# A change to a kernel

A Trainium2 kernel in raw Bass. Each change is traced through the code before it is run; then its result is given, and at the end why.

## The inputs

From the reference program:

~~~python
D_MODEL = 1024
BATCH = 1
SEQ = 2048
DEPTH = 1
GRID_W = 64
CTX_LEN = 256
MIX_W = D_MODEL
HEAD_DIM = 64
GDN_W = MIX_W // 2
HGRN_W = MIX_W - GDN_W
GDN_HEADS = GDN_W // HEAD_DIM
HGRN_HEADS = HGRN_W // HEAD_DIM
CONV_W = 3
CHUNK = 64
D_FF = 4 * D_MODEL
N_MOD = 6
EPS = 1e-6
LB_FLOOR = 1e-30
IN_SIZES = (3 * GDN_W, GDN_W, 4 * GDN_HEADS, HGRN_W, HGRN_W, HGRN_W, HGRN_W, HGRN_W)
N_IN = 4 * GDN_W + 4 * GDN_HEADS + 5 * HGRN_W
kernel_name = 'hybrid_gdn_hgrn2_prefix_dit'
_drawn_inputs = setup_inputs
def setup_inputs(seed: int = 0) -> dict:
    key = jax.random.key(seed)
    ks = jax.random.split(key, 20)
    nrm = lambda k, shape, s: jax.random.normal(k, shape, jnp.float32) * s
    x = nrm(ks[0], (BATCH, SEQ, D_MODEL), 1.0)
    c = nrm(ks[1], (BATCH, D_MODEL), 1.0)
    ctx = nrm(ks[2], (BATCH, CTX_LEN, D_MODEL), 1.0)
    c_ctx = nrm(ks[3], (D_MODEL,), 1.0)
    w_mod = nrm(ks[4], (DEPTH, D_MODEL, N_MOD * D_MODEL), D_MODEL ** -0.5)
    b_mod = nrm(ks[5], (DEPTH, N_MOD * D_MODEL), 0.02)
    norm1_g = 1.0 + nrm(ks[6], (DEPTH, D_MODEL), 0.05)
    norm2_g = 1.0 + nrm(ks[7], (DEPTH, D_MODEL), 0.05)
    w_in = nrm(ks[8], (DEPTH, D_MODEL, N_IN), D_MODEL ** -0.5)
    conv_w = nrm(ks[9], (DEPTH, CONV_W, 3 * GDN_W), CONV_W ** -0.5)
    a_log = jnp.log(jax.random.uniform(ks[10], (DEPTH, 2, GDN_HEADS), jnp.float32, 1.0, 16.0))
    dt_bias = jnp.log(jnp.expm1(jax.random.uniform(ks[11], (DEPTH, 2, GDN_HEADS), jnp.float32, 1e-3, 1e-1)))
    gdn_norm_g = 1.0 + nrm(ks[12], (DEPTH, HEAD_DIM), 0.05)
    hgrn_norm_g = 1.0 + nrm(ks[13], (DEPTH, HEAD_DIM), 0.05)
    lb_logits = nrm(ks[14], (DEPTH, 2, HGRN_W), 0.5)
    w_out = nrm(ks[15], (DEPTH, MIX_W, D_MODEL), MIX_W ** -0.5)
    w_mlp1 = nrm(ks[16], (DEPTH, D_MODEL, D_FF), D_MODEL ** -0.5)
    w_mlp2 = nrm(ks[17], (DEPTH, D_FF, D_MODEL), D_FF ** -0.5)
    final_g = 1.0 + nrm(ks[18], (D_MODEL,), 0.05)
    return {'x': x, 'c': c, 'ctx': ctx, 'c_ctx': c_ctx, 'w_mod': w_mod, 'b_mod': b_mod,
            'norm1_g': norm1_g, 'norm2_g': norm2_g, 'w_in': w_in, 'conv_w': conv_w,
            'a_log': a_log, 'dt_bias': dt_bias, 'gdn_norm_g': gdn_norm_g, 'hgrn_norm_g': hgrn_norm_g,
            'lb_logits': lb_logits, 'w_out': w_out, 'w_mlp1': w_mlp1, 'w_mlp2': w_mlp2, 'final_g': final_g}
def setup_inputs(seed=0):
    import zlib
    import numpy as np
    out = dict(_drawn_inputs(seed))
    spreads = {}
    factors = {'ctx': 6.992, 'c_ctx': 5.646, 'gdn_norm_g': 3.738, 'hgrn_norm_g': 4.815}
    for name, (base, spread) in spreads.items():
        noise = np.random.default_rng([zlib.crc32(name.encode()), seed]).standard_normal(out[name].shape)
        drawn = base * np.exp(spread * noise) if base else spread * noise
        out[name] = __import__('jax').numpy.asarray(drawn.astype(out[name].dtype))
    for name, factor in factors.items():
        out[name] = (out[name] * factor).astype(out[name].dtype)
    return out
~~~

## The kernel

This version passes the check below. Parts that the changes do not touch are left out, as marked.

~~~python
from contextlib import ExitStack
import numpy as np
import concourse.bass as bass
from concourse import mybir
from concourse.alu_op_type import AluOpType as ALU
F32 = mybir.dt.float32
F32R = mybir.dt.float32r
I32 = mybir.dt.int32
ACT = mybir.ActivationFunctionType
AX_X = mybir.AxisListType.X
ds = bass.ds
P = 128
D = 1024
KT = D // P
SEQ, CTX = 2048, 256
TOK = CTX + SEQ
HD = 64
HEADS = 8
PAIRS = HEADS // 2
GRID_W = 64
ROWS = SEQ // GRID_W
CH = 64
NCH = TOK // CH
CCH = CTX // CH
# ... lines 25 to 29 left out
TB = 512
NB = SEQ // TB
EPS = 1e-6
LB_FLOOR = 1e-30
V_BMOD, V_G1, V_G2, V_GF, V_CONV, V_LB, V_GDN, V_HGRN, V_END = 0, 48, 56, 64, 72, 108, 116, 117, 118
# ... lines 35 to 74 left out
def phase_front(nc, e):
# ... lines 76 to 79 left out
    with ExitStack() as ctx:
        def sb(n, s, dt=F32):
            return ctx.enter_context(nc.sbuf_tensor(n, s, dt))
        def sem(n):
            return ctx.enter_context(nc.semaphore("n_" + n))
# ... lines 85 to 93 left out
        pt = ctx.enter_context(nc.psum_tensor("n_pt", [P, 3, 512], F32))
# ... lines 95 to 105 left out
        stored = [sem("st%d" % i) for i in range(3)]
        c_turned, sc_ready, r_turned, cols_ready = sem("c_turned"), sem("sc"), sem("r_turned"), sem("cols")
# ... lines 108 to 112 left out
        turned, copied, u_ready, hi_ready, lo_ready = sem("turned"), sem("copied"), sem("u"), sem("hi"), sem("lo")
# ... lines 114 to 119 left out
        with nc.Block() as block:
            @block.sync
            def _(sp):
# ... lines 123 to 138 left out
                def store(b):
                    for j in range(2):
                        sp.wait_ge(copied, 8 * b + 4 * j + 4)
                        g = 8 * b + 4 * j
                        sp.dma_start(e.xT[4 * j:4 * j + 4, :, (b - 1) * TB:b * TB].rearrange("k p t -> p k t"),
                                     xt[:, g % RING:g % RING + 4, :]).then_inc(stored[g // 4 % 3], 16)
# ... lines 145 to 160 left out
                for i in range(3):
                    sp.wait_ge(stored[i], 16 * len([q for q in range(2, 10) if q % 3 == i]))
# ... lines 163 to 171 left out
            def _(pe):
# ... lines 173 to 197 left out
                nc.tensor.transpose(cc[:, C_SC:C_SC + 16], crow[:, :], e.ident[0:16, 0:16]).then_inc(c_turned, 1)
                pe.wait_ge(sc_ready, 1)
                for k in range(KT):
                    products(k)
                    if k == 1:
                        pe.wait_ge(vec_in, 16 * 10)
                        nc.tensor.transpose(cc[:, 0:V_END], rows[0:V_END, :], e.ident[0:V_END, 0:V_END]).then_inc(r_turned, 1)
# ... lines 205 to 221 left out
            def _(act):
# ... lines 223 to 254 left out
                def copy(b, k):
                    g, n = 8 * b + k, BLOCKS[b][0] * P
                    act.wait_ge(turned, g + 1)
                    if g >= RING:
                        act.wait_ge(u_ready, g - RING + 1)
                        q = (g - RING) // 4
                        if q >= 2:
                            act.wait_ge(stored[q % 3], 16 * len([r for r in range(2, q + 1) if r % 3 == q % 3]))
                    nc.scalar.activation(xt[:, g % RING, 0:n], pt[:, g % 3, 0:n], ACT.Copy).then_inc(copied, 1)
# ... lines 264 to 288 left out
            def _(dve):
# ... lines 290 to 292 left out
                dve.tensor_copy(e.cols[:, :], cc[:, 0:V_END]).then_inc(cols_ready, 1)
# ... lines 294 to 341 left out
                def low(b, k):
# ... lines 343 to 346 left out
                    dve.scalar_tensor_tensor(e.h_lo[b][:, k, :], ur[:, g % UR, 0:n], e.mod[:, s0 + k:s0 + k + 1],
                                             e.h_hi[b][:, k, :].bitcast(F32), ALU.add, ALU.subtract).then_inc(lo_ready, 1)
# ... lines 349 to 355 left out
                dve.tensor_tensor(e.mod[:, 0:16], m[:, 0, :], bm, ALU.add).then_inc(chain, 1)
                dve.tensor_tensor(e.mod[:, 48:64], m[:, 1, :], bm, ALU.add).then_inc(chain, 1)
# ... lines 358 to 380 left out
def phase_project(nc, e):
    with ExitStack() as ctx:
        def sb(n, s, dt=F32):
            return ctx.enter_context(nc.sbuf_tensor(n, s, dt))
        def sem(n):
            return ctx.enter_context(nc.semaphore(n))
# ... lines 387 to 459 left out
        with nc.Block() as block:
            @block.sync
            def _(sp):
                sp.wait_ge(w_lo, 1)
                sp.dma_start(raw[:, 0], win[:, :, P:2 * P]).then_inc(w_in[0], 16)
                def load(m):
                    sp.wait_ge(w_lo, m + 2)
                    sp.dma_start(raw[:, (m + 1) % 2], win[:, :, (m + 2) * P:(m + 3) * P]).then_inc(w_in[(m + 1) % 2], 16)
                def store_ab(dst, rows, src, d):
                    dst = dst.rearrange("c h t -> h c t")
                    for q in range(4):
# ... lines 471 to 473 left out
                        sp.dma_start(dst[:, CCH + n * q:CCH + n * (q + 1)], r[:, 0:n]).then_inc(ab_out, 16)
# ... lines 475 to 483 left out
                def store(m):
# ... lines 485 to 487 left out
                    for h in range(2):
# ... lines 489 to 491 left out
                        sp.dma_start(d[:, NCH:NCH + CCH, :], r[:, 0:CCH]).then_inc(y_out[m % 2], 16)
# ... lines 493 to 572 left out
            def _(pool):
                def load(x):
# ... lines 575 to 579 left out
                for x in range(MC * KT):
# ... lines 581 to 589 left out
                    else:
                        nc.gpsimd.tensor_scalar(w, w, sc, None, ALU.mult).then_inc(m_part, 1)
                        pool.wait_ge(m_part, done + 1)
                        nc.gpsimd.tensor_tensor(macc[:, :], macc[:, :], w, ALU.add).then_inc(m_part, 1)
# ... lines 594 to 600 left out
            def _(act):
# ... lines 602 to 607 left out
                nc.scalar.activation(whi[:, 0].rearrange("p k (q r) -> p k q r", q=4),
                                     raw[:, 0, :, 0:AB_W].unsqueeze(2).to_broadcast([P, KT, 4, AB_W]), ACT.Copy).then_inc(w_hi, 1)
# ... lines 610 to 636 left out
                def silu(m, j):
# ... lines 638 to 641 left out
                    if m < QK:
# ... lines 643 to 645 left out
                        nc.scalar.activation(srow[:, at:at + w], y, ACT.Square).then_inc(sq_ready, 1)
# ... lines 647 to 680 left out
                def one_kind(kind, col, has, b):
                    bl = blocks_of(has)
                    n = len(bl)
                    with act.Fori(0, TILES // 2) as i:
                        for u in range(2):
# ... lines 686 to 688 left out
                            def full(j):
# ... lines 690 to 721 left out
            def _(dve):
# ... lines 723 to 736 left out
                dve.tensor_tensor(g, g, m, ALU.add).then_inc(ab_d, 1)
# ... lines 738 to 742 left out
                dve.memset(m[:, 0:AL:CH], 0.0).then_inc(ab_d, 1)
                dve.wait_ge(ab_d, 5)
                dve.tensor_tensor_scan(ab_c, m, g, 0.0, ALU.mult, ALU.add).then_inc(ab_d, 1)
                dve.wait_ge(ab_d, 6)
                dve.memset(m[:, 0:AL:CH], 1.0).then_inc(ab_d, 1)
                dve.memset(m[:, CH - 1:AL:CH], 0.0).then_inc(ab_d, 1)
                dve.wait_ge(ab_d, 8)
                dve.tensor_tensor_scan(g[:, ::-1], m[:, ::-1], g[:, ::-1], 0.0, ALU.mult, ALU.add).then_inc(ab_d, 1)
                def conv(m, j):
# ... lines 752 to 754 left out
                    lo, hi = (1 if j < 2 else 0), (w - 1 if j in (0, 4) else w)
                    dve.wait_ge(begun, s + 1)
                    dve.scalar_tensor_tensor(y[:, at + lo:at + w], pgf[:, c + lo - 1:c + w - 1], tap(m, 0), y[:, at + lo:at + w],
                                             ALU.mult, ALU.add).then_inc(conv_a, 1)
# ... lines 759 to 761 left out
                    dve.scalar_tensor_tensor(y[:, at:at + hi], pgf[:, c + 1:c + 1 + hi], tap(m, 2), y[:, at:at + hi],
                                             ALU.mult, ALU.add).then_inc(group_free, 1)
# ... lines 764 to 789 left out
                def one_kind(kind, col, has, b):
                    with dve.Fori(0, TILES // 2) as i:
                        for u in range(2):
# ... lines 793 to 795 left out
                            if kind in ("hff", "hfb"):
# ... lines 797 to 801 left out
                                dve.tensor_scalar(yrow[u][:, :], yrow[u][:, :], par[:, 0:1], par[:, 1:2], ALU.mult, ALU.add).then_inc(mul_done, 1)
# ... lines 803 to 805 left out
                            if kind == "hq":
                                dve.wait_ge(act_y, i * 8 + (b.acty + 4 * u + 4))
                                for row in (yrow[u], srow):
                                    dve.tensor_scalar(row[:, 0:SEQ], row[:, 0:SEQ], float(HD) ** -0.5, None, ALU.mult).then_inc(mul_done, 1)
# ... lines 810 to 813 left out
                dve.tensor_tensor(e.mod[:, 16:48], modps, e.cols[:, V_BMOD + 16:V_BMOD + 48], ALU.add).then_inc(m_part, 1)
# ... lines 815 to 819 left out
def phase_gdn(nc, e):
    with nc.cleanup_on_exit(), ExitStack() as ctx:
        def sb(n, s, dt=F32):
            return ctx.enter_context(nc.sbuf_tensor(n, s, dt))
        def sem(n):
            return nc.alloc_semaphore(name=n)
# ... lines 826 to 873 left out
        with nc.Block() as block:
            @block.sync
            def _(sp):
                prime(sp, o_out)
                def load_rows(i, n):
                    for g in range(2):
                        v = e.sgam[g][ds(chunks(i, n)[g], 1)].rearrange("c (a h) t -> h c a t", h=2)
                        for h in range(2):
                            sp.dma_start(grow[h * HD:(h + 1) * HD, g:g + 1],
                                         v[h].unsqueeze(0).to_broadcast([HD, 1, PAIRS, CH])).then_inc(grow_in, 16)
# ... lines 884 to 893 left out
                def store(i, m):
                    sp.wait_ge(o_ready, at(i, m, 1, 2))
                    for g in range(2):
                        sp.dma_start(e.so[g][ds(chunks(i, m)[g], 1)].rearrange("c p a d -> (c p) a d"), o[:, g]).then_inc(o_out, 16)
# ... lines 898 to 1161 left out
            def _(pool):
# ... lines 1163 to 1179 left out
                def take_colb(i, n):
                    st = i + n if i is not None else n
                    nc.gpsimd.tensor_copy(colb[:, :, :, :].unsqueeze(2), colq[:, 3:5, ds(st, 1)])
                    nc.gpsimd.tensor_copy(glb[:, :, :].rearrange("p g (o s) -> p o (g s)", o=1),
                                          glq[:, ds(st, 1)].rearrange("p o g w h -> p o (g w h)")).then_inc(colb_ready, 1)
# ... lines 1185 to 1191 left out
                def body(i, n, a, c, pre):
# ... lines 1193 to 1197 left out
                    if a:
                        pool.wait_ge(tt_half, at(i, n, 1, 1))
                        pool.wait_ge(c_ready, at(i, n, 1, 1))
                        nc.gpsimd.tensor_tensor(tt[:, :, :, :], tt[:, :, :, :], c2[:, :, :, :], ALU.add).then_inc(tt_init, 1)
# ... lines 1202 to 1212 left out
            def _(dve):
# ... lines 1214 to 1231 left out
                def body(i, n, a, c, pre):
# ... lines 1233 to 1276 left out
                    def state():
                        dve.wait_ge(kdvn_done, at(i, m, 1, 1))
                        dve.wait_ge(s1_ready, at(i, m, 1, 1))
                        dve.tensor_tensor(heads_first(s), heads_first(s1), pd[:, :, 1], ALU.add).then_inc(s_ready, 1)
                    def output():
# ... lines 1282 to 1284 left out
                        dve.tensor_tensor(o[:, :, :, :], o1[:, :, :, :], pb[:, :, 0], ALU.add).then_inc(o_ready, 1)
# ... lines 1286 to 1309 left out
def phase_hgrn_context(nc, e):
    with ExitStack() as ctx:
        def sb(n, s, dt=F32):
            return ctx.enter_context(nc.sbuf_tensor(n, s, dt))
        def sem(n):
            return ctx.enter_context(nc.semaphore(n))
# ... lines 1316 to 1319 left out
        load, ones_set, scanned, decayed = sem("c_load"), sem("c_ones"), sem("c_scan"), sem("c_dec")
        turned, copied, summed, taken = sem("c_turned"), sem("c_copied"), sem("c_summed"), sem("c_taken")
        vturned, vcopied = sem("c_vturned"), sem("c_vcopied")
        with nc.Block() as block:
            @block.sync
            def _(sp):
                for dst, src in ((f, e.shf), (k, e.shk), (v, e.shv)):
                    sp.dma_start(dst[:, :, :], src[:, :, 0:CTX].rearrange("h p t -> p h t")).then_inc(load, 16)
            @block.vector
            def _(dve):
                dve.memset(sc[:, :, :], 1.0).then_inc(ones_set, 1)
                dve.wait_ge(ones_set, 1)
                dve.wait_ge(load, 48)
# ... lines 1333 to 1353 left out
            def _(pe):
                pe.wait_ge(load, 48)
# ... lines 1356 to 1380 left out
def phase_hgrn_chunks(nc, e):
    with nc.cleanup_on_exit(), ExitStack() as ctx:
        def sb(n, s, dt=F32):
            return ctx.enter_context(nc.sbuf_tensor(n, s, dt))
        def sem(n):
            return nc.alloc_semaphore(name=n)
# ... lines 1387 to 1403 left out
        py = ctx.enter_context(nc.psum_tensor("b_py", [P, PAIRS, C2], F32))
        const_in, go, load_go, warm = sem("b_const"), sem("b_go"), sem("b_load_go"), sem("b_warm")
        f_in, k_in, q_in, v_in = ([[sem(f"b_{n}_in{g}{p}") for p in range(2)] for g in range(2)] for n in "fkqv")
# ... lines 1407 to 1412 left out
        qdr_ready, stored, gt_done = sems("qdr"), sems("st"), sems("gt")
# ... lines 1414 to 1452 left out
        with nc.Block() as block:
            @block.sync
            def _(sp):
                def load(g, i, m):
# ... lines 1457 to 1471 left out
                    lo, hi = slice(0, HD), slice(HD, P)
# ... lines 1473 to 1483 left out
                    sp.dma_start(qb[g][p][lo], pairs(e.shq, tok)).then_inc(q_in[g][p], 16)
                    sp.dma_start(qb[g][p][hi], pairs(e.shqr, rev)).then_inc(q_in[g][p], 16)
                    sp.dma_start(fb[g][p][lo], heads(e.shf, lo, lat)).then_inc(f_in[g][p], 16)
# ... lines 1487 to 1493 left out
                    sp.dma_start(ks[g][p][lo], heads(e.shk, lo, lat)).then_inc(k_in[g][p], 16)
# ... lines 1495 to 1507 left out
            def _(pe):
                lo, hi = slice(0, HD), slice(HD, P)
                def head(g, i, m):
# ... lines 1511 to 1517 left out
                    pe.wait_ge(q_in[g][p], got(i, m, 32))
# ... lines 1519 to 1604 left out
                def warm_up():
                    idle = px[:, :, :, :].rearrange("p x h d -> p x (h d)")[:, 1, 0:3 * P]
                    for _ in range(10):
                        last = nc.tensor.matmul(idle, e.ident, e.cst[:, :, :], start=True, stop=True)
# ... lines 1609 to 1631 left out
            def _(act):
# ... lines 1633 to 1649 left out
                def tail(g, i, m):
# ... lines 1651 to 1653 left out
                    if i is not None or m:
                        act.wait_ge(stored[g], at(i, m, 32, 0))
                    act.dma_start(e.sqd[0:HD, :, ds(tok, C2)], qp[g][p][0:HD]).then_inc(stored[g], 16)
# ... lines 1657 to 1664 left out
                    act.dma_start(e.sqd[HD:P, :, ds(tok, C2)], qdr[g][hi]).then_inc(stored[g], 16)
# ... lines 1666 to 1688 left out
                for g in range(2):
                    act.wait_ge(stored[g], 32 * NP)
# ... lines 1691 to 1747 left out
            def _(dve):
                def attend(g, i, m, l):
# ... lines 1750 to 1755 left out
                    for which, y in ((1, pf[:, g, :, 0:HD // 2]), (0, pb[:, g, :, 0:HD // 2])):
# ... lines 1757 to 1760 left out
                        last = dve.copy_predicated(half(am[g][p][:, :, :], l, which),
                                                   where.unsqueeze(1).to_broadcast([P, HEADS, n, 1 << l]),
# ... lines 1763 to 1788 left out
                def head(g, i, m):
                    p = m % 2
                    dve.wait_ge(q_in[g][m % 2], got(i, m, 32))
                    dve.wait_ge(f_in[g][m % 2], got(i, m, 32))
                    if i is not None or m >= 2:
                        dve.wait_ge(stored[g], at(i, m, 32, -32))
# ... lines 1795 to 1804 left out
                                level(g, i, j, l)
                        if c and l in (1, 3):
                            tail(l // 2, i, j - 1)
                        if pre and l in (4, 5):
                            head(l - 4, i, j + 1)
                steps(dve, first, body)
def phase_hgrn_states(nc, e):
    NS = NC2 + NL2
    with ExitStack() as ctx:
        def sb(n, s, dt=F32):
            return ctx.enter_context(nc.sbuf_tensor("s_" + n, s, dt))
        def sem(n):
            return ctx.enter_context(nc.semaphore("s_" + n))
        st = sb("st", [P, 4, NL2, HD])
        qd = sb("qd", [P, 2, 2, SEQ])
        o, sq = sb("o", [P, 2, SEQ]), sb("sq", [P, SEQ])
        rt, gs = sb("rt", [HEADS, TB]), sb("gs", [P, 1 + NL2, HEADS])
        pick, spread = sb("pick", [P, NB * HEADS]), sb("spread", [HEADS, NB, P])
        yb, gb = sb("yb", [P, 2, SEQ]), sb("gb", [P, 2, SEQ])
# ... lines 1824 to 1830 stand in the diff
            @block.sync
            def _(sp):
                sp.dma_start(pick[:, :], e.consts[:, K_PICK, 0:NB * HEADS]).then_inc(const_in, 16)
                sp.dma_start(spread[:, :, :], e.consts[0:HEADS, K_SPREAD:K_SPREAD + NB, :]).then_inc(const_in, 16)
                for a in range(PAIRS):
                    if a >= 2:
                        sp.wait_ge(full, a - 1)
                    sp.dma_start(qd[:, a % 2], e.sqd[:, 2 * a:2 * a + 2, :]).then_inc(q_in[a % 2], 16)
                    if a >= 2:
                        sp.wait_ge(gated, a - 1)
# ... lines 1841 to 1854 stand in the diff
                eng.tensor_tensor(yb[:, a % 2], yb[:, a % 2], gb[:, a % 2], ALU.mult).then_inc(ready, 1)
            @block.gpsimd
            def _(pool):
                for a in range(PAIRS - 1):
                    gate(pool, a, gated)
            @block.tensor
            def _(pe):
                def outputs(a):
                    pe.wait_ge(q_in[a % 2], 16 * (a // 2 + 1))
                    if a:
                        pe.wait_ge(o_sum, a)
                    pe.wait_ge(ordered, 4 * (a + 1))
                    for c in range(NL2):
                        for x in range(2):
                            last = nc.tensor.matmul(ps[x * HD:x * HD + HD, c * C2:(c + 1) * C2], st[:, (2 * a + x) % 4, c, :],
                                                    qd[:, a % 2, x, c * C2:(c + 1) * C2], start=True, stop=True)
                    last.then_inc(full, 1)
                def sums(a):
                    pe.wait_ge(squared, a + 1)
                    if a:
                        pe.wait_ge(root, a)
                    for b in range(NB):
                        last = nc.tensor.matmul(pn[:, :], pick[:, b * HEADS:(b + 1) * HEADS], sq[:, b * TB:(b + 1) * TB],
                                                start=(b == 0), stop=(b == NB - 1))
                    last.then_inc(normed, 1)
                def spreads(a):
                    pe.wait_ge(inv, a + 1)
                    for b in range(NB):
                        n = NB * a + b
# ... lines 1884 to 1899 left out
            def _(act):
                def order(h):
                    act.wait_ge(scanned, 2 * NL2 * (h // 2 + 1) - 1 + h % 2)
                    if h >= 4:
                        act.wait_ge(full, h // 2 - 1)
                    nc.scalar.activation(st[0:HD, h % 4], e.delta[0:HD, 1:1 + NL2, h, :], ACT.Copy).then_inc(ordered, 1)
                    nc.scalar.activation(st[HD:P, h % 4], e.delta[HD:P, 1:1 + NL2, h, :][:, ::-1], ACT.Copy).then_inc(ordered, 1)
                def square(a):
# ... lines 1908 to 1910 left out
                    nc.scalar.activation(sq[:, :], o[:, a % 2], ACT.Square).then_inc(squared, 1)
                def roots(a):
                    act.wait_ge(normed, a + 1)
                    if a:
                        act.wait_ge(spread_done, NB * a)
# ... lines 1916 to 1935 left out
            def _(dve):
                def scan(a):
                    for t in range(1, 1 + NL2):
                        for x in range(2):
# ... lines 1940 to 1942 left out
                            dve.scalar_tensor_tensor(e.delta[:, t, h, :], e.delta[:, t - 1, h, :], gs[:, t, h:h + 1],
                                                     e.delta[:, t, h, :], ALU.mult, ALU.add).then_inc(scanned, 1)
                def add(a):
                    dve.wait_ge(full, a + 1)
                    if a >= 2:
                        dve.wait_ge(squared, a - 1)
                        dve.wait_ge(done, NB * (a - 1))
                    dve.tensor_tensor(o[:, a % 2], ps[:, :], e.oi[:, a, :], ALU.add).then_inc(o_sum, 1)
# ... lines 1951 to 1953 left out
                def scale(a):
                    cols = TB // ROWS
                    for b in range(NB):
                        n = NB * a + b
                        dve.wait_ge(spread_done, n + 1)
                        if b == 0 and a >= 2:
                            dve.wait_ge(stored[a % 2], 16)
                        dst = yb[:, a % 2].rearrange("p (r c) -> p c r", c=GRID_W)[:, b * cols:(b + 1) * cols, :]
                        dve.scalar_tensor_tensor(dst, o[:, a % 2, b * TB:(b + 1) * TB].rearrange("p (c r) -> p c r", r=ROWS),
                                                 e.cols[:, V_HGRN:V_HGRN + 1], bc[:, n % 3, :].rearrange("p (c r) -> p c r", r=ROWS),
# ... lines 1964 to 1967 left out
                add(0)
                scan(2)
                add(1)
                inverse(0)
                scan(3)
                for a in range(PAIRS):
                    scale(a)
                    if a + 2 < PAIRS:
                        add(a + 2)
# ... lines 1977 to 1979 left out
def phase_hgrn(nc, e):
    with ExitStack() as ctx:
        e.delta = ctx.enter_context(nc.sbuf_tensor("h_delta", [P, NC2 + NL2, HEADS, HD], F32))
        e.gtot = ctx.enter_context(nc.sbuf_tensor("h_gtot", [P, NC2 + NL2, HEADS], F32))
        e.oi = ctx.enter_context(nc.sbuf_tensor("h_oi", [P, PAIRS, SEQ], F32))
        phase_hgrn_context(nc, e)
        phase_hgrn_chunks(nc, e)
        phase_hgrn_states(nc, e)
def phase_merge(nc, e):
    G = TB // CH
    with ExitStack() as ctx:
        def sb(n, s, dt=F32):
# ... lines 1992 to 2003 stand in the diff
            sem("y_" + n) for n in ("add", "sq", "sum", "root", "inv", "scaled", "turned", "gated"))
# ... lines 2005 to 2021 stand in the diff
                        sp.dma_start(e.o_x1[:, 0], e.xT[:, :, 0:TB].rearrange("k p t -> p k t")).then_inc(e.o_x_in[0], 16)
            @block.scalar
            def _(act):
                for b in range(NB):
                    p = b % 2
# ... lines 2027 to 2033 stand in the diff
                    act.dma_start(e.sy[0:PAIRS, :, b * TB:(b + 1) * TB].rearrange("a p t -> p a t"), y[:, p]).then_inc(stored[p], 16)
                for p in range(2):
                    act.wait_ge(stored[p], 16 * NB // 2)
            @block.tensor
            def _(pe):
                for b in range(NB):
                    p = b % 2
                    pe.wait_ge(scaled, b + 1)
                    if b >= 2:
                        pe.wait_ge(gated, b - 1)
                    for c in range(G):
# ... lines 2045 to 2051 stand in the diff
            def _(dve):
# ... lines 2053 to 2059 stand in the diff
                    dve.tensor_reduce(ms[:, :, :], sq[:, :, :, :], AX_X, ALU.add).then_inc(summed, 1)
# ... lines 2061 to 2072 stand in the diff
    with ExitStack() as ctx:
        def sb(n, s, dt=F32):
            return ctx.enter_context(nc.sbuf_tensor(n, s, dt))
        def sem(n):
            return ctx.enter_context(nc.semaphore("o_" + n))
        h_hi, h_lo = sb("o_h_hi", [P, KT, TB], F32R), sb("o_h_lo", [P, KT, TB], F32R)
        f_hi, f_lo = sb("o_f_hi", [P, KT, TB], F32R), sb("o_f_lo", [P, KT, TB], F32R)
        y_hi, y_lo = sb("o_y_hi", [P, KT, TB], F32R), sb("o_y_lo", [P, KT, TB], F32R)
        x1, yraw, raw = e.o_x1, e.o_yraw, e.o_raw
        w_hi, w_lo = sb("o_w_hi", [P, 2, KT, P], F32R), sb("o_w_lo", [P, 2, KT, P], F32R)
        rl, sq, ut = sb("o_rl", [P, 3, TB]), sb("o_sq", [P, 3, TB]), sb("o_ut", [P, 3, TB])
        rt = sb("o_rt", [P, 3, TB])
        st = sb("o_st", [P, 2, D])
# ... lines 2086 to 2088 left out
        pt = ctx.enter_context(nc.psum_tensor("o_pt", [P, 2, TB], F32))
# ... lines 2090 to 2093 left out
        added, rectified, f_sq, f_hi_ready, f_lo_ready = sem("added"), sem("relu"), sem("f_sq"), sem("f_hi"), sem("f_lo")
        sq_ready, sq_used, sq_summed, root, inv = sem("sq"), sem("sq_used"), sem("sq_summed"), sem("root"), sem("inv")
# ... lines 2096 to 2106 left out
        for b in range(NB):
            for j in range(FC):
                group("1", b, j)
                if j == FC - 1 and 1 <= b < NB - 1:
# ... lines 2111 to 2116 left out
        chains = sorted([(place["o", b, 0], "n", b) for b in range(NB)] + [(place["2", b, FC - 1], "f", b) for b in range(NB)])
# ... lines 2118 to 2138 left out
        def y_of(i):
# ... lines 2140 to 2146 left out
        with nc.Block() as block:
            @block.sync
            def _(sp):
# ... lines 2150 to 2156 left out
                def y_load(b, quarters=range(4)):
# ... lines 2158 to 2166 left out
                def store(b, t):
                    n = 4 * b + t
                    sp.wait_ge(staged, 2 * (n + 1))
                    sp.dma_start(e.out[0, n * P:(n + 1) * P, :], st[:, n % 2]).then_inc(out_st[n % 2], 16)
                y_load(0, (0, 1))
                for i in range(LAST):
                    if i + 2 < N:
                        weights(i + 2)
                    if i == 0:
                        y_load(1)
                        x_load(1)
                    if i == 20:
                        y_load(2)
                    if i == 60:
                        y_load(3)
# ... lines 2182 to 2186 left out
                for p in range(2):
                    sp.wait_ge(out_st[p], 16 * SEQ // P // 2)
            @block.gpsimd
            def _(pool):
                for c, (_, kind, b) in enumerate(chains):
                    for s in range(KT):
                        n = KT * c + s
                        pool.wait_ge(sq_ready, n + 1)
                        if s == 0:
                            if c >= 3:
                                _, old, ob = chains[c - 3]
                                if old == "n":
                                    pool.wait_ge(u_ready, KT * (ob + 1))
                                else:
                                    pool.wait_ge(sq_summed, c - 2)
                            nc.gpsimd.tensor_copy(rt[:, c % 3, :], sq[:, n % 3, :]).then_inc(sq_used, 1)
                        else:
                            pool.wait_ge(sq_used, n)
                            nc.gpsimd.tensor_tensor(rt[:, c % 3, :], rt[:, c % 3, :], sq[:, n % 3, :], ALU.add).then_inc(sq_used, 1)
            @block.tensor
            def _(pe):
                def unit(i):
# ... lines 2209 to 2211 left out
                    if i >= 4:
                        if units[i - 4][0] == "1":
                            pe.wait_ge(rectified, rect_no[i - 3])
                        else:
                            pe.wait_ge(added, add_no[i - 3])
# ... lines 2217 to 2240 left out
                def turn(b, t):
                    for g in range(2):
# ... lines 2243 to 2246 left out
                        for k in range(4 * g, 4 * g + 4):
                            last = nc.tensor.transpose(pt[:, g, (k % 4) * P:(k % 4 + 1) * P], x1[:, b % 2, k, t * P:(t + 1) * P], e.ident)
# ... lines 2249 to 2257 left out
            def _(act):
# ... lines 2259 to 2268 left out
                def square(c, s):
                    p, kind, b = chains[c]
                    n = KT * c + s
                    act.wait_ge(added, add_no[p + s + 1])
                    if n >= 3:
                        act.wait_ge(sq_used, n - 2)
                    nc.scalar.activation(sq[:, n % 3, :], x1[:, b % 2, s, :], ACT.Square).then_inc(sq_ready, 1)
# ... lines 2276 to 2289 left out
                def relu(i):
# ... lines 2291 to 2297 left out
                    nc.scalar.activation(f_hi[:, s, :], rl[:, n % 3, :], ACT.Square).then_inc(f_hi_ready, 1)
                def stage(b, t):
                    for g in range(2):
# ... lines 2301 to 2306 left out
                        nc.scalar.activation(st[:, n % 2, g * TB:(g + 1) * TB], pt[:, g, :], ACT.Copy,
# ... lines 2308 to 2311 left out
                for i in range(LAST):
# ... lines 2313 to 2318 left out
                    for b, k in y_of(i):
# ... lines 2320 to 2330 left out
            def _(dve):
# ... lines 2332 to 2334 left out
                def y_split(b, k):
                    hi, lo = y_pair(b)
                    dve.wait_ge(y_hi_ready, KT * b + (FIRST.index(k) if b == 0 else k) + 1)
                    dve.tensor_tensor(lo[:, k, :], yraw[:, k, :], hi[:, k, :].bitcast(F32), ALU.subtract).then_inc(y_lo_ready, 1)
                def add(i):
# ... lines 2340 to 2345 left out
                    else:
                        dve.wait_ge(added, add_no[place["2", b, j - 1] + s + 1] if j else add_no[place["o", b, 0] + s + 1])
                    dve.scalar_tensor_tensor(x, pg[:, i % 4, :], e.mod[:, gate:gate + 1], x, ALU.mult, ALU.add).then_inc(added, 1)
# ... lines 2349 to 2366 left out
                def low(b, k):
                    n = KT * b + k
                    dve.wait_ge(h_hi_ready, n + 1)
                    dve.scalar_tensor_tensor(h_lo[:, k, :], ut[:, n % 3, :], e.mod[:, M_SHIFT2 + k:M_SHIFT2 + k + 1],
                                             h_hi[:, k, :].bitcast(F32), ALU.add, ALU.subtract).then_inc(h_lo_ready, 1)
                def final(c, b, k):
                    dve.wait_ge(sq_ready, KT * c + k + 1)
                    dve.tensor_scalar(x1[:, b % 2, k, :], x1[:, b % 2, k, :], e.cols[:, V_GF + k:V_GF + k + 1],
# ... lines 2375 to 2378 left out
                for i in range(LAST):
                    if i + 1 < N:
                        split(i + 1)
                    for b, k in y_of(i):
# ... lines 2383 to 2394 left out
                    if i < N:
                        if units[i][0] == "1":
                            rest(i)
                        else:
                            add(i)
                    if at_step(i, KT + 2) is not None:
                        inverse(at_step(i, KT + 2))
def phase_tail(nc, e):
    with ExitStack() as ctx:
        def sem(n):
            return ctx.enter_context(nc.semaphore("o_" + n))
# ... lines 2406 to 2412 left out
def program(nc, a):
    e = Env()
    e.x, e.c, e.ctx, e.c_ctx, e.w_mod, e.b_mod = (a[n] for n in ("x", "c", "ctx", "c_ctx", "w_mod", "b_mod"))
# ... lines 2416 to 2419 left out
    with ExitStack() as ctx:
        def dram(n, s):
            return nc.dram_tensor("scr_" + n, s, F32, kind="Internal").ap()
        def sb(n, s, dt=F32):
            return ctx.enter_context(nc.sbuf_tensor(n, s, dt))
        e.xT = dram("xT", [KT, P, SEQ])
        e.skqv = dram("kqv", [P, NCH + CCH, 3 * PAIRS, CH])
        e.sga, e.sgb = dram("ga", [PAIRS, P, SEQ]), dram("gb", [PAIRS, P, SEQ])
        e.shq, e.shqr, e.shv = dram("hq", [PAIRS, P, SEQ]), dram("hqr", [PAIRS, P, SEQ]), dram("hv", [PAIRS, P, TOK])
        e.shf, e.shk = dram("hf", [HEADS, P, TOK]), dram("hk", [HEADS, P, TOK])
        e.sgam, e.sbeta = dram("gam", [2, NCH + CCH, HEADS, CH]), dram("beta", [2, NCH + CCH, HEADS, CH])
        e.sqd, e.sy = dram("qd", [P, HEADS, SEQ]), dram("y", [KT, P, SEQ])
        e.so = dram("o", [2, NCH + CCH, P, PAIRS, HD])
        e.cst = sb("cst", [P, 3, P])
        e.ident, e.ones, e.onebd = e.cst[:, K_ID, :], e.cst[:, K_ONE, :], e.cst[:, K_BD, :]
        e.cols, e.mod, e.gain = sb("cols", [P, V_END]), sb("mod", [P, 64]), sb("gain", [P, 24])
# ... lines 2436 to 2439 left out
        with ExitStack() as hctx:
            e.p_w_in = [hctx.enter_context(nc.semaphore("p_w_in%d" % i)) for i in range(2)]
            e.p_raw = hctx.enter_context(nc.sbuf_tensor("p_raw", [P, 2, KT, P], F32))
            e.h_at = {}
            def token_blocks(name):
                out = []
                for b in range(1 + NB):
                    e.h_at[name + str(b)] = nc.sbuf_base
                    out.append(hctx.enter_context(nc.sbuf_tensor(name + str(b), [P, KT, TB if b else CTX], F32R)))
                return out
            e.h_hi, e.h_lo = token_blocks("h_hi"), token_blocks("h_lo")
# ... lines 2451 to 2456 stand in the diff
          "gdn_norm_g", "hgrn_norm_g", "lb_logits", "w_out", "w_mlp1", "w_mlp2", "final_g"]
def kernel(**inputs):
    import concourse.bacc as bacc
    from concourse.bass_utils import run_bass_kernel_spmd
    nc = bacc.Bacc("TRN2", target_bir_lowering=False, num_devices=1)
    arrays = {n: np.ascontiguousarray(inputs[n]) for n in INPUTS}
    arrays["consts"] = constants()
    a = {n: nc.dram_tensor("in_" + n, v.shape, F32, kind="ExternalInput").ap() for n, v in arrays.items()}
    a["out"] = nc.dram_tensor("out_y", (1, SEQ, D), F32, kind="ExternalOutput").ap()
    program(nc, a)
    r = run_bass_kernel_spmd(nc, [{"in_" + n: v for n, v in arrays.items()}], core_ids=[0])
    return r.results[0]["out_y"]
~~~

## The check

Each version is built for the chip and then run in the instruction-level simulator with its race detector on. The run must end, and the outputs must be finite and agree with the reference within bounds. A version can fail by a data race, a semaphore race, a deadlock, NaN or inf, wrong values, a read of memory that it has not written, or a refusal by the build. The simulator fills memory that was never written with NaN and refuses most reads of bytes that still belong to an earlier tile.

## Change 1, to the kernel above

~~~diff
--- before.py
+++ after.py
@@ -1824,7 +1824,12 @@
         ps = ctx.enter_context(nc.psum_tensor("s_ps", [P, SEQ], F32))
         pn = ctx.enter_context(nc.psum_tensor("s_pn", [HEADS, TB], F32))
         bc = ctx.enter_context(nc.psum_tensor("s_bc", [P, 3, TB], F32))
-        q_in, g_in, stored = ([sem(n + "0"), sem(n + "1")] for n in ("q_in", "g_in", "st"))
+        G, at = TB // CH, nc.sbuf_base
+        e.y_of = nc.alloc_sbuf_tensor_at("y_of0", [P, G, PAIRS, HD], F32, offset=at)
+        e.y_ob = nc.alloc_sbuf_tensor_at("y_ob0", [P, G, PAIRS, HD], F32, offset=at + 4 * TB * PAIRS // 2)
+        e.y_ga = nc.alloc_sbuf_tensor_at("y_ga0", [P, PAIRS, TB], F32, offset=at + 4 * TB * PAIRS)
+        q_in, g_in = ([sem(n + "0"), sem(n + "1")] for n in ("q_in", "g_in"))
+        stored = e.s_stored
         const_in, decays, scanned, ordered, full, o_sum, squared, normed, root, inv, spread_done, done, gated, gated_last = (
             sem(n) for n in ("const", "gs", "scan", "ord", "full", "o", "sqd", "nrm", "root", "inv", "bc", "done", "gated", "gated_last"))
         with nc.Block() as block:
@@ -1841,14 +1846,15 @@
                     sp.dma_start(gb[:, a % 2], e.sgb[a]).then_inc(g_in[a % 2], 16)
                     if a >= 2:
                         sp.dma_start(e.sy[PAIRS + a - 2], yb[:, a % 2]).then_inc(stored[a % 2], 16)
+                for t, d in ((e.y_of, 0), (e.y_ob, 1)):
+                    sp.dma_start(t[:, :, :, :], e.so[d, CCH:CCH + G].rearrange("n p a d -> p n a d")).then_inc(e.y_load[0], 16)
+                sp.dma_start(e.y_ga[:, :, :], e.sga[:, :, 0:TB].rearrange("a p t -> p a t")).then_inc(e.y_load[0], 16)
                 for a in range(PAIRS - 2, PAIRS):
                     if a == PAIRS - 1:
                         sp.wait_ge(gated_last, 1)
                     else:
                         sp.wait_ge(gated, a + 1)
                     sp.dma_start(e.sy[PAIRS + a], yb[:, a % 2]).then_inc(stored[a % 2], 16)
-                for p in range(2):
-                    sp.wait_ge(stored[p], 32)
             def gate(eng, a, ready):
                 eng.wait_ge(done, NB * (a + 1))
                 eng.wait_ge(g_in[a % 2], 16 * (a // 2 + 1))
@@ -1992,12 +1998,13 @@
             return ctx.enter_context(nc.sbuf_tensor(n, s, dt))
         def sem(n):
             return ctx.enter_context(nc.semaphore(n))
-        of, ob = sb("y_of", [P, 2, G, PAIRS, HD]), sb("y_ob", [P, 2, G, PAIRS, HD])
+        of = [e.y_of, sb("y_of1", [P, G, PAIRS, HD])]
+        ob = [e.y_ob, sb("y_ob1", [P, G, PAIRS, HD])]
         sq = sb("y_sq", [P, G, PAIRS, HD])
         ms = sb("y_ms", [P, G, PAIRS])
-        ga, y = sb("y_ga", [P, 2, PAIRS, TB]), sb("y_y", [P, 2, PAIRS, TB])
+        ga, y = [e.y_ga, sb("y_ga1", [P, PAIRS, TB])], sb("y_y", [P, 2, PAIRS, TB])
         pt = ctx.enter_context(nc.psum_tensor("y_pt", [P, 2, PAIRS, TB], F32))
-        load = [sem("y_load0"), sem("y_load1")]
+        load = e.y_load
         stored = [sem("y_st0"), sem("y_st1")]
         wo = e.w_out[0]
         added, squared, summed, root, inv, scaled, turned, gated = (
@@ -2005,17 +2012,19 @@
         with nc.Block() as block:
             @block.sync
             def _(sp):
-                for b in range(NB):
+                for b in range(1, NB):
                     p = b % 2
                     if b >= 2:
                         sp.wait_ge(turned, b - 1)
                         sp.wait_ge(gated, b - 1)
                     for t, d in ((of, 0), (ob, 1)):
-                        sp.dma_start(t[:, p], e.so[d, CCH + b * G:CCH + (b + 1) * G].rearrange("n p a d -> p n a d")).then_inc(load[p], 16)
-                    sp.dma_start(ga[:, p], e.sga[:, :, b * TB:(b + 1) * TB].rearrange("a p t -> p a t")).then_inc(load[p], 16)
+                        sp.dma_start(t[p][:, :, :, :], e.so[d, CCH + b * G:CCH + (b + 1) * G].rearrange("n p a d -> p n a d")).then_inc(load[p], 16)
+                    sp.dma_start(ga[p][:, :, :], e.sga[:, :, b * TB:(b + 1) * TB].rearrange("a p t -> p a t")).then_inc(load[p], 16)
                     if b == 1:
                         for i in range(2):
                             sp.dma_start(e.o_raw[:, i], wo[:, i * P:(i + 1) * P].rearrange("(k p) c -> p k c", p=P)).then_inc(e.o_w_in[i], 16)
+                        for q in range(2):
+                            sp.wait_ge(e.s_stored[q], 32)
                         for i in range(PAIRS // 2, PAIRS):
                             sp.dma_start(e.o_yraw[:, 2 * i:2 * i + 2], e.sy[2 * i:2 * i + 2, :, 0:TB].rearrange("k p t -> p k t")
                                          ).then_inc(e.o_y_in[i], 16)
@@ -2027,7 +2036,7 @@
                     act.wait_ge(added, b + 1)
                     if b >= 1:
                         act.wait_ge(summed, b)
-                    nc.scalar.activation(sq[:, :, :, :], of[:, p], ACT.Square).then_inc(squared, 1)
+                    nc.scalar.activation(sq[:, :, :, :], of[p][:, :, :, :], ACT.Square).then_inc(squared, 1)
                     act.wait_ge(summed, b + 1)
                     nc.scalar.activation(ms[:, :, :], ms[:, :, :], ACT.Sqrt, bias=e.eps[:, :], scale=1.0 / HD).then_inc(root, 1)
                     act.wait_ge(gated, b + 1)
@@ -2045,7 +2054,7 @@
                         for a in range(PAIRS):
                             for lo in (0, HD):
                                 last = nc.tensor.matmul(pt[lo:lo + HD, p, a, c * CH:(c + 1) * CH],
-                                                        of[lo:lo + HD, p, c, a, :], e.ident[lo:lo + HD, lo:lo + HD],
+                                                        of[p][lo:lo + HD, c, a, :], e.ident[lo:lo + HD, lo:lo + HD],
                                                         start=True, stop=True)
                     last.then_inc(turned, 1)
             @block.vector
@@ -2053,7 +2062,7 @@
                 for b in range(NB):
                     p = b % 2
                     dve.wait_ge(load[p], 48 * (b // 2 + 1))
-                    dve.tensor_tensor(of[:, p], of[:, p], ob[:, p], ALU.add).then_inc(added, 1)
+                    dve.tensor_tensor(of[p][:, :, :, :], of[p][:, :, :, :], ob[p][:, :, :, :], ALU.add).then_inc(added, 1)
                     dve.wait_ge(squared, b + 1)
                     if b >= 1:
                         dve.wait_ge(scaled, b)
@@ -2061,12 +2070,12 @@
                     dve.wait_ge(root, b + 1)
                     dve.reciprocal(ms[:, :, :], ms[:, :, :]).then_inc(inv, 1)
                     dve.wait_ge(inv, b + 1)
-                    dve.tensor_tensor(of[:, p], of[:, p], ms[:, :, :].unsqueeze(3).to_broadcast([P, G, PAIRS, HD]),
+                    dve.tensor_tensor(of[p][:, :, :, :], of[p][:, :, :, :], ms[:, :, :].unsqueeze(3).to_broadcast([P, G, PAIRS, HD]),
                                       ALU.mult).then_inc(scaled, 1)
                     dve.wait_ge(turned, b + 1)
                     if b >= 2:
                         dve.wait_ge(stored[p], 16 * (b // 2))
-                    dve.scalar_tensor_tensor(y[:, p], pt[:, p], e.cols[:, V_GDN:V_GDN + 1], ga[:, p],
+                    dve.scalar_tensor_tensor(y[:, p], pt[:, p], e.cols[:, V_GDN:V_GDN + 1], ga[p][:, :, :],
                                              ALU.mult, ALU.mult).then_inc(gated, 1)
 def phase_out(nc, e):
     FC = FF // D
@@ -2451,6 +2460,8 @@
             phase_front(nc, e)
             phase_project(nc, e)
         phase_gdn(nc, e)
+        e.s_stored = [ctx.enter_context(nc.semaphore("s_st%d" % i)) for i in range(2)]
+        e.y_load = [ctx.enter_context(nc.semaphore("y_load%d" % i)) for i in range(2)]
         phase_hgrn(nc, e)
         phase_tail(nc, e)
 INPUTS = ["x", "c", "ctx", "c_ctx", "w_mod", "b_mod", "norm1_g", "norm2_g", "w_in", "conv_w", "a_log", "dt_bias",
~~~

### Trace

1. The hunks in order.
 - Hunk 1 (states phase) places `y_of0`, `y_ob0` and `y_ga0` at fixed offsets from `at = nc.sbuf_base`. It takes `stored` from `e.s_stored`.
 - Hunk 2 adds three loads on the sync queue, each adding 16 to `e.y_load[0]`, and removes the final wait for `stored[p]` at 32.
 - Hunk 3 (merge) makes `of`, `ob` and `ga` lists whose slot 0 is the prefetched tensor, and takes `load` from `e.y_load`.
 - Hunk 4 starts the load loop at block 1 and adds waits for `e.s_stored[q]` at 32 before the `e.sy` reads.
 - Hunks 5 to 8 re-index `of`, `ob` and `ga` in ACT, PE and DVE.
 - Hunk 9 creates the four semaphores in `program`.

2. Sizes of the new tensors. `G = TB // CH` is 512 // 64 = 8, with PAIRS = 4 and HD = 64.
 - `y_of0` is `[P, G, PAIRS, HD]` in F32, so per partition it holds 8 * 4 * 64 = 2048 elements, or 8192 bytes.
 - `y_ob0` has the same shape and is also 8192 bytes.
 - `y_ga0` is `[P, PAIRS, TB]`: 4 * 512 = 2048 elements, 8192 bytes.

3. Their offsets.
 - `y_of0` is at `at`, covering [at, at + 8192).
 - `y_ob0` is at `at + 4 * TB * PAIRS // 2`. Python evaluates 4 * 512 * 4 = 8192, then // 2 = 4096, so it covers [at + 4096, at + 12288).
 - `y_ga0` is at `at + 4 * TB * PAIRS` = at + 8192, covering [at + 8192, at + 16384).

 Do these intervals meet? `y_of0` and `y_ob0` share [at + 4096, at + 8192). `y_ob0` and `y_ga0` share [at + 8192, at + 12288). The factor 4 is the byte width of F32, so the offsets are in bytes. If they were elements, `at` itself, a running base in the SBUF address space, would not fit the sum. The halving would suit a tensor of 4096 bytes, but each has 8192.

4. Could the shape really need only half? The source `e.so[d, CCH:CCH + G]` is 8 chunks of `[P, PAIRS, HD]`, as declared by `e.so = dram("o", [2, NCH + CCH, P, PAIRS, HD])`. Rearranged to "p n a d" that is 8 * 4 * 64 elements per partition. The whole tile is written: `t[:, :, :, :]` is the destination. Nothing leaves the second half unused.

5. The writes into the shared bytes.
 - The loop `for t, d in ((e.y_of, 0), (e.y_ob, 1))` issues two `sp.dma_start` calls back to back with no wait between.
 - A third DMA into `e.y_ga` follows, again with no wait.

 The first writes chunks 4 to 7 of `y_of0` into [at + 4096, at + 8192). The second writes chunks 0 to 3 of `y_ob0` into the same bytes, and its chunks 4 to 7 go to the bytes where the third writes pairs 0 and 1 of `y_ga0`. All three are on SP. Does the queue order them? The Trainium skill, on the DMA engines page, says that two DMAs through the same engine are not ordered in their writes, and that the ordering available is the completion semaphore. No `sp.wait_ge(e.y_load[0], ...)` stands between them. These are unordered write-write accesses to the same SBUF bytes, on every run.

6. What follows in merge, if it runs. DVE waits `load[0]` at 48 and computes `of[0] + ob[0]` into `of[0]`. That output also overwrites the low half of `ob[0]`, and the `of` operand already carries `ob` data in chunks 4 to 7. The first 512 latent tokens of the GDN half would therefore be wrong in any landing order, since two tensors cannot both keep the shared bytes. So values are wrong too, behind the race.

7. Do the tensors lie over anything else live? `at` is read after `yb` and `gb` are taken, the last SBUF tensors in the printed allocation list. In the states phase the new range is therefore above them. In merge the bases fall back to before `e.delta`. `delta`, `gtot`, `oi` and the states tensors come to well over 150 KiB, while merge takes y_of1, y_ob1, y_sq and y_ga1 at 8192 each, y_y at 16384 and ms at 128, about 48 KiB. `o_x1`, `o_yraw` and `o_raw` add 32768, 16384 and 8192 if placed lower. Their allocation lines are left out, but at these sizes the sum stays below `at`. The new range adds 16 KiB at the top. The total cannot be formed fully from the printed lines.

8. The removed wait. `stored[p]` reaching 32 was awaited before the states phase ended. Now the `e.sy` reads in merge follow `sp.wait_ge(e.s_stored[q], 32)`. Stores a = 0, 2 go to `stored[0]` and a = 1, 3 to `stored[1]`, so each totals 32, and the wait is met. The `yb` bytes still being read lie near `at`, above merge's tensors by the sizes in step 7. In `scale`, the wait `dve.wait_ge(stored[a % 2], 16)` for a >= 2 still guards the reuse of `yb`, because the second store on that semaphore comes only after `gated` for that a, which follows that same wait. That closes the semaphore question there.

9. Counts on `load`. Slot 0 receives 48 from the prefetch and 48 from b = 2, which is issued after `turned` >= 1 and `gated` >= 1, both later than DVE's wait at 48. DVE asks 48 and then 96. Slot 1 receives 48 at b = 1 and 48 at b = 3. At b = 3 the waits are `turned` and `gated` >= 2. No count falls short, so no hang shows here.

10. Sources of the prefetch. `e.so` is stored in `phase_gdn` under `o_out`, and `e.sga` in `phase_project`. The code ending those phases is left out, but merge read both before, and the prefetch still comes two phases after `phase_gdn`. The re-indexed operands, such as `of[p][lo:lo + HD, c, a, :]`, keep shape and memory and are legal for PE, ACT and DVE.

11. Weighing. The half-size offset makes three tensors overlap, and three DMAs with no wait write the shared bytes. The race detector should meet that in the states phase, before merge computes the wrong sum. A refusal of overlapping placement by the builder is not shown by any printed line. The forecast is a data race first, with wrong values behind it.

Verdict before the run: it fails with a data race (chance of passing: 3 in 100).

### Result

The version failed with a data race.

~~~text
RaceCondition: Single-core race (core 0)
WRITE(y_ob0_13611) without proper synchronization with prior op WRITE(y_of0_13610) that updates y_load0 to 16, but this WRITE only waited on y_load0 >= 0 since its last clear or decrement (2 increments before that are not counted). Both are SDMA packets (numbered per (queue, engine) ring, over the whole run, in the order their producers registered them): prior is packets on HWDGE queue of SP (qSPDynamicHW) engines 0,1,2,3,4,5,6,7,8,9,10,11,12,13,14,15 (#706 on engine 0); current is packets on HWDGE queue of SP (qSPDynamicHW) engines 0,1,2,3,4,5,6,7,8,9,10,11,12,13,14,15 (#707 on engine 0): sam [cut]
Prior Instruction I-13632 :  SP DMACopy out=[dt.float32@y_of0_13610_set:[[2048, 128], [256, 8], [1, 256]]] in=[dt.float32@scr_o_set+131072:[[256, 128], [32768, 8], [1, 256]]] queue=qSPDynamicHW mode=Copy oob_is_err=True cce_op=AluOpType.bypass single_packet=False ant_dge_precooked=True  update:S[y_load0]+=16
Current Instruction I-13633 :  SP DMACopy out=[dt.float32@y_ob0_13611_set:[[2048, 128], [256, 8], [1, 256]]] in=[dt.float32@scr_o_set+1441792:[[256, 128], [32768, 8], [1, 256]]] queue=qSPDynamicHW mode=Copy oob_is_err=True cce_op=AluOpType.bypass single_packet=False ant_dge_precooked=True  update:S[y_load0]+=16
~~~

## Trying a fix

Steps 3 and 5 found this fault. The message's prior #706 is the `y_of0` load and its current #707 the `y_ob0` load, offset by 4096 for 8192-byte tensors. `y_ga0`, offset by 8192, must move too: the repair needs offsets 8192 and 16384.

~~~diff
--- before.py
+++ after.py
@@ -1827,6 +1827,6 @@
         G, at = TB // CH, nc.sbuf_base
         e.y_of = nc.alloc_sbuf_tensor_at("y_of0", [P, G, PAIRS, HD], F32, offset=at)
-        e.y_ob = nc.alloc_sbuf_tensor_at("y_ob0", [P, G, PAIRS, HD], F32, offset=at + 4 * TB * PAIRS // 2)
-        e.y_ga = nc.alloc_sbuf_tensor_at("y_ga0", [P, PAIRS, TB], F32, offset=at + 4 * TB * PAIRS)
+        e.y_ob = nc.alloc_sbuf_tensor_at("y_ob0", [P, G, PAIRS, HD], F32, offset=at + 4 * TB * PAIRS)
+        e.y_ga = nc.alloc_sbuf_tensor_at("y_ga0", [P, PAIRS, TB], F32, offset=at + 2 * 4 * TB * PAIRS)
         q_in, g_in = ([sem(n + "0"), sem(n + "1")] for n in ("q_in", "g_in"))
         stored = e.s_stored
~~~

The three ranges become adjacent and disjoint, so the three loads need no order among themselves; DVE's wait for 48 covers all. The prefetch range grows from 16384 to 24576 bytes per partition. With 16 latent double chunks, the likely value of `NL2`, the printed tensors and this range come to about 204 KiB, a little under the usable 208 KiB. Left-out allocations, or a race hidden behind the removed wait, are the remaining risks. Chance of passing: 86 in 100.

The patched version passed the check.

The run confirms that the two new offsets remove the fault and that the larger range fits; the patched version was not run on a chip. The patch cures the fault: each prefetch tensor has its own bytes, and no order is added. It gives up 8192 more bytes per partition and keeps the whole prefetch. The two offsets were not tested apart. The forecast's "about 204 KiB" guesses at left-out lines, `NL2` among them.

## Why change 1 failed

The deciding rule is on the Trainium skill's DMA page: DMAs on one queue are not ordered in their writes; only a completion semaphore orders them. Loads on the sync queue may therefore be issued with no wait between them only if their destinations are disjoint, whether or not they share a semaphore.

In the kernel before the change, `sb("y_of", ...)`, `sb("y_ob", ...)` and `sb("y_ga", ...)` gave each tensor its own bytes.

A chip would be harmed (not run): by the code, two full tensors cannot both survive in shared bytes, whichever write lands last.

The trace in hindsight. The forecast was right, by the right cause. Step 3 decided it, and step 5 then named the exact pair of writes and the missing wait.

Step 10 is false where it says the prefetch comes "two phases after `phase_gdn`"; `phase_hgrn_states` is the third, after `phase_hgrn_context` and `phase_hgrn_chunks`. Step 6 also overstates: that `of` "already carries `ob` data in chunks 4 to 7" holds only where the second write lands last, though its conclusion of wrong sums does not need it. Its claim that the first 512 latent tokens are wrong "in any landing order" is too wide as well: where the three loads land in the order of issue, chunks 0 to 3 of both operands arrive whole.

Step 7 rests partly on left-out lines: the "150 KiB" needs `NC2` and `NL2`, and the places of `o_x1`, `o_yraw` and `o_raw` are assumed. Step 10 also leans on an unseen end of `phase_gdn`.

The failing run stopped at the race, not at a refusal of the overlap by the build, which settles the doubt in step 11. The wrong sums in merge were never reached; the patched version lacks their cause, since its three ranges are disjoint. Its pass also agrees with steps 8 and 9, which found the moved `stored` wait and the `load` counts sound.

To carry over. When a change places tensors that are in use at the same time by hand with byte offsets, compute each tensor's bytes per partition and check that every offset step is at least that size, before counting semaphores on the DMAs that fill them.
